# A change to a kernel

A Trainium2 kernel in Tile. Each change is traced through the code before it is run; then its result is given, and at the end why.

## The inputs

From the reference program:

~~~python
D_MODEL = 1024
BATCH = 1
SEQ = 512
DEPTH = 2
GRID_W = 64
CTX_LEN = 256
HEAD_DIM = 64
MIX_WIDTH = D_MODEL
NA_WIDTH = MIX_WIDTH // 4
NA_HEADS = NA_WIDTH // HEAD_DIM
NA_WIN_ROWS = 8
NA_WIN_COLS = 16
SSD_WIDTH = MIX_WIDTH // 2
SSD_HEADDIM = 64
SSD_HEADS = SSD_WIDTH // SSD_HEADDIM
SSD_GROUPS = 2
SSD_HEADS_PER_GROUP = SSD_HEADS // SSD_GROUPS
SSD_STATE = 128
SSD_CONV = 5
SSD_CHUNK = 128
SSD_CONV_CH = SSD_WIDTH + 2 * SSD_GROUPS * SSD_STATE
GQA_WIDTH = MIX_WIDTH - NA_WIDTH - SSD_WIDTH
GQA_Q_HEADS = GQA_WIDTH // HEAD_DIM
GQA_KV_HEADS = GQA_Q_HEADS // 2
GQA_REP = GQA_Q_HEADS // GQA_KV_HEADS
Q_BLOCK = 128
ROPE_THETA = 10000.0
ROPE_PAIRS = HEAD_DIM // 4
NA_IN = 3 * NA_WIDTH
SSD_IN = SSD_WIDTH + SSD_CONV_CH + 2 * SSD_HEADS
GQA_IN = GQA_WIDTH + 2 * GQA_KV_HEADS * HEAD_DIM
IN_WIDTH = NA_IN + SSD_IN + GQA_IN
FFN_HIDDEN = -(-(8 * D_MODEL) // (3 * 256)) * 256
EPS = 1e-6
kernel_name = 'hybrid_na_ssd_gqa_dit_block'
def setup_inputs(seed: int = 0) -> dict:
    key = jax.random.key(seed)
    ks = jax.random.split(key, 26)
    f32 = jnp.float32
    L = DEPTH
    def nrm(k, shape, scale):
        return jax.random.normal(k, shape, f32) * scale
    dt0 = jnp.exp(jax.random.uniform(ks[12], (L, 2, SSD_HEADS), f32, math.log(1e-3), math.log(1e-1)))
    return {
        'x': nrm(ks[0], (BATCH, SEQ, D_MODEL), 1.0),
        'c': nrm(ks[1], (BATCH, D_MODEL), 1.0),
        'ctx': nrm(ks[2], (BATCH, CTX_LEN, D_MODEL), 1.0),
        'c_ctx': nrm(ks[3], (D_MODEL,), 1.0),
        'mod_w': nrm(ks[4], (L, D_MODEL, 6 * D_MODEL), 0.5 * D_MODEL ** -0.5),
        'mod_b': nrm(ks[5], (L, 6 * D_MODEL), 0.01),
        'norm_attn_w': 1.0 + nrm(ks[6], (L, D_MODEL), 0.05),
        'norm_ffn_w': 1.0 + nrm(ks[7], (L, D_MODEL), 0.05),
        'w_in': nrm(ks[8], (L, D_MODEL, IN_WIDTH), D_MODEL ** -0.5),
        'na_rpb': nrm(ks[9], (L, NA_HEADS, 2 * NA_WIN_ROWS - 1, 2 * NA_WIN_COLS - 1), 0.1),
        'ssd_conv_w': nrm(ks[10], (L, SSD_CONV, SSD_CONV_CH), SSD_CONV ** -0.5),
        'ssd_conv_b': nrm(ks[11], (L, SSD_CONV_CH), 0.01),
        'ssd_dt_bias': dt0 + jnp.log(-jnp.expm1(-dt0)),
        'ssd_a_log': jnp.log(jax.random.uniform(ks[13], (L, 2, SSD_HEADS), f32, 1.0, 16.0)),
        'ssd_d': 1.0 + nrm(ks[14], (L, SSD_HEADS), 0.05),
        'ssd_norm_w': 1.0 + nrm(ks[15], (L, SSD_WIDTH), 0.05),
        'q_norm_w': 1.0 + nrm(ks[16], (L, HEAD_DIM), 0.05),
        'k_norm_w': 1.0 + nrm(ks[17], (L, HEAD_DIM), 0.05),
        'w_out': nrm(ks[18], (L, MIX_WIDTH, D_MODEL), MIX_WIDTH ** -0.5),
        'ffn_w_gate': nrm(ks[19], (L, D_MODEL, FFN_HIDDEN), D_MODEL ** -0.5),
        'ffn_w_up': nrm(ks[20], (L, D_MODEL, FFN_HIDDEN), D_MODEL ** -0.5),
        'ffn_w_down': nrm(ks[21], (L, FFN_HIDDEN, D_MODEL), FFN_HIDDEN ** -0.5),
        'final_norm_w': 1.0 + nrm(ks[22], (D_MODEL,), 0.05),
    }
def setup_inputs(seed=0):
    import zlib
    import numpy as np
    out = dict(_drawn_inputs(seed))
    spreads = {}
    factors = {'mod_b': 3.386,
     'na_rpb': 35.344,
     'ssd_conv_b': 8.0,
     'ssd_d': 5.556,
     'ssd_norm_w': 3.674,
     'q_norm_w': 8.0,
     'k_norm_w': 8.0,
     'norm_ffn_w': 2.699}
    for name, (base, spread) in spreads.items():
        noise = np.random.default_rng([zlib.crc32(name.encode()), seed]).standard_normal(out[name].shape)
        drawn = base * np.exp(spread * noise) if base else spread * noise
        out[name] = __import__('jax').numpy.asarray(drawn.astype(out[name].dtype))
    for name, factor in factors.items():
        out[name] = (out[name] * factor).astype(out[name].dtype)
    return out
~~~

## The kernel

This version passes the check below. Parts that the changes do not touch are left out, as marked.

~~~python
import math
from contextlib import ExitStack
import concourse.bass as bass
import concourse.tile as tile
from concourse import mybir
from concourse._compat import with_exitstack
F32 = mybir.dt.float32
F32R = mybir.dt.float32r
AF = mybir.ActivationFunctionType
ALU = mybir.AluOpType
AX = mybir.AxisListType
P = 128
D = 1024
KB = 8
NX = 512
NC = 256
NT = NX + NC
# ... lines 18 to 21 left out
def hybrid_kernel(ctx: ExitStack, tc: tile.TileContext, a, out, dbg=None):
    nc = tc.nc
    dbg = dbg or {}
    cst = ctx.enter_context(tc.tile_pool(name="cst", bufs=1))
    sb = ctx.enter_context(tc.tile_pool(name="sb", bufs=1))
    ps = ctx.enter_context(tc.tile_pool(name="ps", bufs=1, space=bass.MemoryType.PSUM))
    dr = ctx.enter_context(tc.tile_pool(name="dr", bufs=1, space=bass.MemoryType.DRAM))
    uid = [0]
    def nm(s):
        uid[0] += 1
# ... lines 32 to 44 stand in the diff
        return T(sb, "MB", 2, list(shape), dt)
    def mc(shape, dt=F32):
        return T(sb, "MC", 1, list(shape), dt)
    def sa(shape=(P, 256), dt=F32):
        return T(sb, "SA", 2, list(shape), dt)
    def sb_(shape=(P, 256), dt=F32):
        return T(sb, "SB", 2, list(shape), dt)
    def tiny(n):
        return T(sb, "tiny", 16, [P, n]) if n <= 16 else T(sb, "tiny96", 4, [P, n])
    def ps_s():
        return T(ps, "S", 2, [P, 1024])
    def ps_t():
# ... lines 57 to 70 stand in the diff
    V.memset(mhalf, -0.5)
    def load_consts():
        ncol = a["cpk1"].shape[1]
        c1 = cst.tile([P, ncol], F32, name="c1", tag="c1")
        nc.scalar.dma_start(c1, a["cpk1"])
        nrow = a["crow"].shape[1]
        c2 = cst.tile([P, nrow], F32, name="c2", tag="c2")
        nc.scalar.dma_start(c2, a["crow"].to_broadcast([P, nrow]))
        pos = [0, 0]
# ... lines 80 to 93 left out
        for l in range(L):
            V.tensor_scalar_mul(r["convw"][l], r["convw"][l], 0.5)
            V.tensor_scalar_mul(r["convb"][l], r["convb"][l], 0.5)
            V.tensor_scalar_mul(r["qnw"][l], r["qnw"][l], 0.125)
            S.activation(r["alog"][l], r["alog"][l], AF.Exp)
            V.tensor_scalar_mul(r["alog"][l], r["alog"][l], -1.0)
        return r
    cs = cst.tile([P, KB, 32], F32, name="cs", tag="cs")
    V.memset(cs, 0.0)
    sg0 = tiny(16)
# ... lines 104 to 155 stand in the diff
        res = []
        for i in range(2):
            c = which * 2 + i
            t = cst.tile([P, 4, 2], F32, name=f"sc{l}_{c}", tag=f"sc{l}_{c}")
            V.scalar_tensor_tensor(
                t, modT[l][c], 1.0, nw[:, 4 * i : 4 * i + 4].unsqueeze(2).to_broadcast([P, 4, 2]),
# ... lines 162 to 165 left out
    def rsqrt_small(ssq, n, inv):
        v = tiny(n)
        V.tensor_scalar(out=v, in0=ssq, scalar1=inv, scalar2=EPS, op0=ALU.mult, op1=ALU.add)
        y = tiny(n)
        G.tensor_tensor(out=y, in0=v, in1=mhalf[:, 0:n], op=ALU.pow)
        t = tiny(n)
        V.tensor_tensor(t, y, y, ALU.mult)
        V.tensor_tensor(t, t, v, ALU.mult)
        V.tensor_scalar(out=t, in0=t, scalar1=-0.5, scalar2=1.5, op0=ALU.mult, op1=ALU.add)
        r = tiny(n)
        V.tensor_tensor(r, y, t, ALU.mult)
        return r
    def parts(ntok):
        return [(0, 0, NX)] + ([(1, NX, NT)] if ntok > NX else [])
    def split(hi, lo, src, scale=None):
        if scale is None:
            S.activation(hi, src, AF.Copy)
            V.tensor_tensor(lo, src, hi.bitcast(F32), ALU.subtract)
        else:
            S.activation(hi, src, AF.Copy, scale=scale)
            V.scalar_tensor_tensor(lo, src, scale, hi.bitcast(F32), ALU.mult, ALU.subtract)
    def make_h(l, xT, rstd, ntok, shi, sc):
# ... lines 188 to 194 left out
        hh, hl = [], []
        for d in range(KB):
            t1 = ma([P, NT]) if d % 2 else mb([P, NT])
            hi = slot(HT[d], F32R)
            lo = slot(HT[8 + d], F32R)
# ... lines 200 to 211 left out
        return hh, hl
    def load_w(src, n):
        raw = T(sb, "wr", 2, [P, n])
        nc.sync.dma_start(raw, src)
        hi = T(sb, "wh", 3, [P, n], F32R)
        lo = T(sb, "wl", 3, [P, n], F32R)
# ... lines 218 to 225 stand in the diff
                for c0, c1 in segs:
                    PE.matmul(
                        pt[:, c0:c1], lhsT=w, rhs=xx[:, c0:c1],
                        start=(k == 0 and i == 0), stop=(k == nk - 1 and i == 2),
                    )
    def proj_as(pt, ws, n, kper, xh, xl, t):
        for k in range(KB):
            wh, wl = ws[k // kper]
            o = (k % kper) * n
            h0, l0 = (z[k][:, t * P : (t + 1) * P] for z in (xh, xl))
            for i, (s, w) in enumerate(((h0, wh), (h0, wl), (l0, wh))):
                PE.matmul(
                    pt[:, 0:n], lhsT=s, rhs=w[:, o : o + n],
                    start=(k == 0 and i == 0), stop=(k == KB - 1 and i == 2),
                )
# ... lines 241 to 254 stand in the diff
        return r
    def attn(Q, K1, K2, Vt, xk, kts, qcols, t2s, ydst):
# ... lines 257 to 264 stand in the diff
            for i, K in enumerate((K1, K2)):
                if xk:
                    PE.matmul(
                        st[:, o0:512], lhsT=Q[:, q0 : q0 + P], rhs=K[:, xk[0] : xk[1]], start=(i == 0), stop=(i == 1)
                    )
                PE.matmul(st[:, 512:768], lhsT=Q[:, q0 : q0 + P], rhs=K[:, 512:768], start=(i == 0), stop=(i == 1))
# ... lines 271 to 317 left out
    def load_tok(tb):
        src = a["x"][tb * P : (tb + 1) * P, :] if tb < 4 else a["ctx"][(tb - 4) * P : (tb - 3) * P, :]
        pt = ps_s()
# ... lines 321 to 333 left out
    C = load_consts()
    mod_b, naw, nfw = C["mod_b"], C["naw"], C["nfw"]
    convb, ssdnw = C["convb"], C["ssdnw"]
    convw = [t.rearrange("p (b j) -> p b j", j=5) for t in C["convw"]]
    dtb, alog, dsk, qnw, knw = (C[k] for k in ("dtb", "alog", "dsk", "qnw", "knw"))
    mU, mL, mSL, mSU = (C["masks"][:, i * P : (i + 1) * P] for i in range(4))
# ... lines 340 to 355 stand in the diff
        xsegs = [(0, NX)]
        asegs = [(0, NX), (NX, NT)]
        osegs = xsegs if last else asegs
        ntt = ntok // P
        sc1 = scale_tiles(l, 1, naw[l])
        hh, hl = make_h(l, xT, rstd, NT, 0, sc1)
# ... lines 362 to 368 left out
        def spill(pt, n, name, scale, perm):
            hi = ma([P, NT], F32R)
            lo = mb([P, NT], F32R)
            if perm:
                pr_ = [(0, 512)] + ([(512, n)] if n > 512 else [])
            else:
                pr_ = [(0, n)]
            for c0, c1 in pr_:
                sv, hv, lv = pt[:, c0:c1], hi[:, c0:c1], lo[:, c0:c1]
                if perm and c0 == 0:
                    sv = sv.rearrange("p (r c) -> p c r", c=64)
                    hv, lv = (z.rearrange("p (c r) -> p c r", r=8) for z in (hv, lv))
                if scale == 1.0:
                    split(hv, lv, sv)
                else:
                    split(hv, lv, sv, scale)
            r = []
            for t in (hi, lo):
                d = dr.tile([P, NT], F32, name=nm(name), tag=nm(name))
                nc.sync.dma_start(d[:, 0:n], t[:, 0:n].bitcast(F32))
                r.append(d)
            return r
# ... lines 391 to 406 stand in the diff
            proj_ws(pt, w[0], w[1], hh, hl, KB, asegs)
            t = mb([P, NT])
            S.activation(
                t[:, 0:512].rearrange("p (c r) -> p c r", r=8), pt[:, 0:512].rearrange("p (r c) -> p c r", c=64),
                AF.Copy,
            )
            S.activation(t[:, 512:768], pt[:, 512:768], AF.Copy)
            for i in range(2):
                pt = ps_t()
                for k in range(3):
                    PE.transpose(pt[:, k * P : (k + 1) * P], t[:, (3 * i + k) * P : (3 * i + k + 1) * P], ident)
                src = pt[:, 0:384].rearrange("p (t j c) -> p t j c", t=3, j=2)
# ... lines 419 to 431 stand in the diff
                rp = a["rpb"][l, h]
                for i, r0 in enumerate((32, 16, 0)):
# ... lines 434 to 440 stand in the diff
                if half < 2:
                    t2 = st["t2"]
                    yv = ydr[b][pr0 : pr0 + 64, 0:512].rearrange("p (r c) -> p r c", c=64)
                    attn(
                        st["q"], st["k"][0], st["k"][1], vsel, (128 * half, 128 * half + 384),
                        [half, half + 1, half + 2, 4, 5], [256 * half, 256 * half + 128],
                        [t2[:, half, :], t2[:, half + 1, :]], yv[:, :, 32 * half : 32 * half + 32],
                    )
                else:
                    attn(
# ... lines 451 to 499 stand in the diff
                    vt[:, t % 3, :, 0:64], vt[:, t % 3, :, 64:128],
# ... lines 501 to 553 stand in the diff
            cp = ma()
            wid = 512 if conly else 770
            G.memset(cp[:, 0:2], 0.0)
            G.memset(cp[:, 514:516], 0.0)
            S.activation(cp[:, 2:514], pt[:, 0:512], AF.Copy)
# ... lines 559 to 561 left out
            ac = mb()
            V.tensor_scalar(
                out=ac[:, 0:wid], in0=cp[:, 0:wid], scalar1=convw[l][:, b, 0:1], scalar2=convb[l][:, b : b + 1],
                op0=ALU.mult, op1=ALU.add,
            )
            for j in range(1, 5):
                V.scalar_tensor_tensor(
                    ac[:, 0:wid], cp[:, j : j + wid], convw[l][:, b, j : j + 1], ac[:, 0:wid], ALU.mult, ALU.add
# ... lines 570 to 582 stand in the diff
                    for k in range(3):
                        t = 3 * i + k
                        PE.transpose(pt[:, k * P : (k + 1) * P], o[:, t * P : (t + 1) * P], ident)
                    src = pt[:, 0:384].rearrange("p (t c) -> p t c", c=P)
                    if b < 4:
                        dst = xs[b // 2][i][:, :, (b % 2) * P : (b % 2) * P + P]
                    else:
                        dst = Bs[b - 4][:, 3 * i : 3 * i + 3, :]
                    S.activation(dst, src, AF.Copy)
            else:
                CT[b - 6] = o
        zsp = [dr.tile([P, 6, 256], F32, name=nm("zsp"), tag=nm("zsp")) for _ in range(2)]
# ... lines 595 to 616 stand in the diff
        s1 = tiny(96)
        s2 = tiny(96)
        V.tensor_scalar_mul(tmp, fl(dtr), -1.0)
        V.tensor_tensor(tmp, fl(dtr), tmp, ALU.min)
        S.activation(e1, tmp, AF.Exp)
# ... lines 622 to 625 left out
        V.tensor_scalar(out=tmp, in0=s2, scalar1=2.0 / 17, scalar2=2.0 / 15, op0=ALU.mult, op1=ALU.add)
        for kk in (13, 11, 9, 7, 5, 3, 1):
# ... lines 628 to 635 left out
        EX = T(sb, "EX", 1, [P, 5, 6, 16])
        S.activation(EX.rearrange("p a c h -> p (a c h)"), pd[:, 0:480], AF.Exp)
        tdt = T(sb, "tdt", 1, [P, 6, 16])
        V.tensor_tensor(tdt[:, :, 0:8], dtv[:, :, 0:8], EX[:, 2, :, 0:8], ALU.mult)
        V.tensor_tensor(tdt[:, :, 8:16], dtv[:, :, 8:16], EX[:, 3, :, 8:16], ALU.mult)
# ... lines 641 to 647 stand in the diff
            return xs[g][c // 3][:, c % 3, :].rearrange("p (h q) -> p h q", q=64)
        def diag(c, g):
            h0 = 4 * g
            ua = ma([P, 4, P])
            la = mb([P, 4, P])
# ... lines 653 to 674 left out
            py = pd[:, 256:512]
# ... lines 676 to 683 left out
            V.tensor_tensor(ydst, py, ydst, ALU.add)
        fo = [4, 5, 0, 1, 2, 3]
        bo = [5, 4, 3, 2, 1, 0]
# ... lines 687 to 703 stand in the diff
                    yof = yo.rearrange("p h q -> p (h q)")
                    for g in range(2):
                        G.tensor_tensor(out=ysl(g, c), in0=ysl(g, c), in1=yof[:, g * 256 : g * 256 + 256], op=ALU.add)
                if i < 5:
                    xe = ma([P, 8, 64])
                    for g in range(2):
                        G.tensor_tensor(
# ... lines 711 to 717 stand in the diff
                            rhs=xe[:, 4 * g : 4 * g + 4, :], start=True, stop=True,
                        )
# ... lines 720 to 791 stand in the diff
                V.scalar_tensor_tensor(
                    xT[d][:, c0:c1], pt[:, c0:c1], mod_ap(l, which, d, v), xT[d][:, c0:c1], ALU.mult, ALU.add
                )
            if sqacc:
# ... lines 796 to 798 left out
                else:
                    sq = mb([P, NT])
                    S.activation(sq[:, 0:ntok], xT[d][:, 0:ntok], AF.Square)
                    V.tensor_tensor(acc[:, 0:ntok], acc[:, 0:ntok], sq[:, 0:ntok], ALU.add)
        def rstd_from_acc():
            pq = ps_sm()
            for tb in range(ntt):
                PE.matmul(
                    pq[:, tb : tb + 1], lhsT=acc[:, tb * P : (tb + 1) * P], rhs=ones[:, 0:1], start=True, stop=True
                )
            return rsqrt_small(pq[:, 0:ntt], ntt, 1.0 / D)
# ... lines 810 to 822 stand in the diff
            gh, gl_ = [], []
# ... lines 824 to 830 stand in the diff
                w = load_w(a["w_up"][l, j].rearrange("p k c -> p (k c)"), 1024)
                pu = ps_s()
# ... lines 833 to 855 stand in the diff
        for i in range(2):
            pt = ps_t()
            for d in range(4):
                PE.transpose(pt[:, d * P : (d + 1) * P], xT[4 * i + d][:, t * P : (t + 1) * P], ident)
            o = (ma if i == 0 else mb)([P, 512])
            V.scalar_tensor_tensor(o, pt, rstd[:, t : t + 1], fw[i], ALU.mult, ALU.mult)
            nc.sync.dma_start(out[t * P : (t + 1) * P, i * 512 : i * 512 + 512], o)
def _layout(inp):
# ... lines 864 to 873 left out
    cols = [wi[:, :, 128 * i : 128 * i + 128] for i in range(6)]
# ... lines 875 to 885 left out
    dr = np.arange(8)[None, None, :] - (q % 8)[:, None, None] + 7
# ... lines 887 to 891 left out
    r["w_up"] = blk(g["ffn_w_up"], 8, 22)
    r["w_down"] = blk(g["ffn_w_down"], 22, 8)
# ... lines 894 to 900 stand in the diff
    per += list(g["ssd_conv_w"].reshape(2, 5, 8, 128).transpose(0, 3, 2, 1).reshape(2, 128, 40))
    per += list(chan(g["ssd_conv_b"], 8)) + list(chan(g["ssd_norm_w"], 4))
    per += [
        (i[:, None] <= i[None, :]).astype(f), (i[:, None] >= i[None, :]).astype(f),
        (i[:, None] > i[None, :]).astype(f), (i[:, None] < i[None, :]).astype(f),
    ]
    for c0, k0 in ((0, 0), (16, 0), (48, 16)):
        qc = c0 + i // 8
        cs = np.clip(qc - 8, 0, 48)
# ... lines 910 to 915 left out
    ac = (t % 64).astype(f)[:, None] * fr[None, :]
# ... lines 917 to 937 left out
~~~

## The check

Each version is built for the chip and then run in the instruction-level simulator with its race detector on. The run must end, and the outputs must be finite and agree with the reference within bounds. A version can fail by a data race, a semaphore race, a deadlock, NaN or inf, wrong values, a read of memory that it has not written, or a refusal by the build. The simulator fills memory that was never written with NaN and refuses most reads of bytes that still belong to an earlier tile. Tile gives a tile its slot at its first write; tiles of one tag take their slots in the order in which the code first writes them, while other ready work may be reordered; a deadlock over slots is found when the kernel is built.

## Change 1, to the kernel above

~~~diff
--- before.py
+++ after.py
@@ -32,13 +32,12 @@
         return f"{s}_{uid[0]}"
     def T(pool, tag, bufs, shape, dt=F32):
         return pool.tile(shape, dt, tag=tag, bufs=bufs, name=nm(tag))
-    XT = ["XF", "XF", "XB", "XB", "K1", "K1", "K2", "K2"]
-    HT = ["HY"] * 4 + ["HQ"] * 2 + ["HG", "HS"] + ["PH"] * 4 + ["PL"] * 4
-    BUFS = {t: (XT + HT).count(t) for t in XT + HT}
+    XT = ["KA", "KB", "QN", "QN", "AHa", "ALa", "AHb", "ALb"]
+    HT = ["HS"] * 4 + ["HZ"] * 4 + ["HA"] * 4 + ["HG"] * 4
+    GT = ["GV"] * 4 + ["GX"] * 4 + ["GB"] * 2 + ["GT"] * 2 + ["GC"] * 2 + ["GK"] * 2
+    BUFS = {t: (XT + HT + GT).count(t) for t in XT + HT + GT}
     def slot(tag, dt=F32, shape=(P, NT)):
         return T(sb, tag, BUFS[tag], list(shape), dt)
-    def gtile(shape=(P, NT), dt=F32):
-        return T(sb, "G", 16, list(shape), dt)
     def ma(shape=(P, 776), dt=F32):
         return T(sb, "MA", 2, list(shape), dt)
     def mb(shape=(P, 776), dt=F32):
@@ -57,14 +56,16 @@
         return T(ps, "PT", 2, [P, 512])
     def ps_sm():
         return T(ps, "sm", 2, [P, 512])
+    WB = {"wr": 2, "wh": 3, "wl": 3}
     V = nc.vector
     S = nc.scalar
     G = nc.gpsimd
     PE = nc.tensor
-    c0 = cst.tile([P, 144], F32, name="c0", tag="c0")
+    c0 = cst.tile([P, 146], F32, name="c0", tag="c0")
     nc.sync.dma_start(c0, a["cpk0"])
     ident = c0[:, 0:P]
     cv = c0[:, P : P + 16]
+    sel = c0[:, P + 16 : P + 18]
     ones = cst.tile([P, P], F32, name="ones", tag="ones")
     V.memset(ones, 1.0)
     mhalf = cst.tile([P, 64], F32, name="mhalf", tag="mhalf")
@@ -104,52 +105,33 @@
     S.activation(sg0, cv, AF.Silu)
     V.tensor_copy(cs[:, :, 0:2], sg0.rearrange("p (k v) -> p k v", v=2))
     modT = [[None] * 12 for _ in range(L)]
-    def mod_group(l, chunks):
-        n = len(chunks)
-        pm = ps_sm()
-        for k in range(KB):
-            for c2 in range(0, n, 2):
-                wt = T(sb, "wr", 2, [P, 2, 512])
-                cA, cB = chunks[c2], chunks[c2 + 1]
-                src = a["mod_w"][l, k * P : (k + 1) * P, :].rearrange("p (c n) -> p c n", n=512)
-                nc.sync.dma_start(wt, src[:, cA : cB + 1 : cB - cA, :])
-                for i in range(2):
-                    j = c2 + i
-                    PE.matmul(
-                        pm[32 * j : 32 * j + 32, :], lhsT=cs[:, k, :], rhs=wt[:, i, :],
-                        start=(k == 0), stop=(k == KB - 1), tile_position=(0, 32 * j),
-                    )
-                yield
-        R = 32 * n
-        ms = ma([P, 512])
-        V.tensor_copy(ms[:R], pm[:R])
-        pt = ps_t()
+    wtag = [0]
+    def mod_chunk(l, c):
+        pm = ps_s()
+        for i in range(4):
+            tag = ("wr", "wh", "wl")[wtag[0] % 3]
+            wtag[0] += 1
+            wt = T(sb, tag, WB[tag], [P, 2, 512])
+            src = a["mod_w"][l, i * 256 : (i + 1) * 256, c * 512 : (c + 1) * 512]
+            nc.sync.dma_start(wt, src.rearrange("(k p) n -> p k n", p=P))
+            for kk in range(2):
+                k = 2 * i + kk
+                j = k % 4
+                PE.matmul(
+                    pm[32 * j : 32 * j + 32, 0:512], lhsT=cs[:, k, :], rhs=wt[:, kk, :],
+                    start=(k < 4), stop=(k >= 4), tile_position=(0, 32 * j),
+                )
+        ms = T(sb, "MS", 1, [P, 512])
+        V.tensor_copy(ms, pm[:, 0:512])
+        pt = pm[:, 512:520]
         for s in range(4):
-            PE.transpose(pt[:, s * P : s * P + R], ms[:R, s * P : (s + 1) * P], ident[:R, :R])
-        ptv = pt.rearrange("p (s q) -> p s q", q=P)
-        for j, c in enumerate(chunks):
-            m = cst.tile([P, 4, 2], F32, name=f"mod{l}_{c}", tag=f"mod{l}_{c}")
-            V.tensor_tensor(
-                m, ptv[:, :, 32 * j : 32 * j + 2],
-                mod_b[l][:, 4 * c : 4 * c + 4].unsqueeze(2).to_broadcast([P, 4, 2]), ALU.add,
-            )
-            modT[l][c] = m
-    def chain(*gens):
-        for g_ in gens:
-            yield from g_
-    filler = [None]
-    def fill(n=1):
-        if filler[0] is None:
-            return
-        for _ in range(n):
-            try:
-                next(filler[0])
-            except StopIteration:
-                filler[0] = None
-                return
-    def drain_fill():
-        while filler[0] is not None:
-            fill()
+            PE.matmul(pt[:, 2 * s : 2 * s + 2], lhsT=ms[:, s * P : (s + 1) * P], rhs=sel, start=True, stop=True)
+        m = cst.tile([P, 4, 2], F32, name=f"mod{l}_{c}", tag=f"mod{l}_{c}")
+        V.tensor_tensor(
+            m, pt.rearrange("p (s v) -> p s v", v=2),
+            mod_b[l][:, 4 * c : 4 * c + 4].unsqueeze(2).to_broadcast([P, 4, 2]), ALU.add,
+        )
+        modT[l][c] = m
     def mod_ap(l, which, d, v):
         return modT[l][which * 2 + d // 4][:, d % 4, v : v + 1]
     def scale_tiles(l, which, nw):
@@ -218,8 +200,9 @@
         S.activation(hi, raw, AF.Copy)
         V.tensor_tensor(lo, raw, hi.bitcast(F32), ALU.subtract)
         return hi, lo
-    def proj_ws(pt, wh, wl, xh, xl, nk, segs, ka=0, kz=None):
-        for k in range(ka, nk if kz is None else kz):
+    def proj_ws(pt, wh, wl, xh, xl, nk, segs, ks=None):
+        order = ks or list(range(nk))
+        for k in order:
             w0 = wh[:, k * P : (k + 1) * P]
             w1 = wl[:, k * P : (k + 1) * P]
             for i, (w, xx) in enumerate(((w0, xh[k]), (w0, xl[k]), (w1, xh[k]))):
@@ -241,14 +224,14 @@
     def load_half(dst, src, r0, half, n):
         nc.sync.dma_start(dst[64 * half : 64 * half + 64, 0:n].bitcast(F32), src[r0 : r0 + 64, 0:n])
     def prep_q(src, r0, n):
-        Q = slot("HQ", F32R)
+        Q = slot("QN", F32R)
         for i in range(2):
             load_half(Q, src[i], r0, i, n)
         return Q
     def prep_k(src, r0):
         r = []
         for i in range(2):
-            K = slot("K1" if i == 0 else "K2", F32R)
+            K = slot("KA" if i == 0 else "KB", F32R)
             for hf in range(2):
                 load_half(K, src[i], r0, hf, NT)
             r.append(K)
@@ -257,8 +240,8 @@
         nkt = len(kts)
         nk = nkt * P
         nq = len(qcols) * P
-        ph = [slot("PH", F32R, (P, 3, 256)) for _ in range((nkt + 2) // 3)]
-        pl = [slot("PL", F32R, (P, 3, 256)) for _ in range((nkt + 2) // 3)]
+        ph = [slot("AH" + "ab"[i], F32R, (P, 3, 256)) for i in range((nkt + 2) // 3)]
+        pl = [slot("AL" + "ab"[i], F32R, (P, 3, 256)) for i in range((nkt + 2) // 3)]
         for qi, q0 in enumerate(qcols):
             st = ps_s()
             o0 = 512 - (xk[1] - xk[0]) if xk else 512
@@ -340,16 +323,26 @@
     nam = C["nam"].rearrange("p (i c) -> p i c", i=3)
     cosT = C["cosT"].rearrange("p (t c) -> p t c", t=4)
     sinT = C["sinT"].rearrange("p (t c) -> p t c", t=4)
-    for _ in mod_group(0, [0, 2]):
-        pass
+    mod_chunk(0, 0)
+    mod_chunk(0, 2)
     for tb in range(4, 6):
         load_tok(tb)
     ssq1 = tiny(6)
     V.tensor_tensor(ssq1, ssq0[:, 0:6], ssq0[:, 6:12], ALU.add)
     rstd = rsqrt_small(ssq1, 6, 1.0 / D)
-    for _ in mod_group(0, [1, 3]):
-        pass
-    filler[0] = chain(mod_group(0, [4, 5, 6, 7]), mod_group(0, [8, 9, 10, 11]))
+    mod_chunk(0, 1)
+    mod_chunk(0, 3)
+    def interleave(*gens):
+        total = max(n for n, _ in gens)
+        pos = [0] * len(gens)
+        for i in range(total):
+            for k, (n, g_) in enumerate(gens):
+                while pos[k] < n and pos[k] * total <= i * n:
+                    next(g_, None)
+                    pos[k] += 1
+        for n, g_ in gens:
+            for _ in g_:
+                pass
     for l in range(L):
         last = l == L - 1
         ntok = NX if last else NT
@@ -391,16 +384,14 @@
         first = [(wblk(i), ps_s(), osegs) for i in range(2)]
         for k in range(KB):
             for w, pt, segs in first:
-                proj_ws(pt, w[0], w[1], hh, hl, KB, segs, k, k + 1)
+                proj_ws(pt, w[0], w[1], hh, hl, KB, segs, [k])
         nqk = [spill(first[i][1], ntok, "nq", 0.125, True) for i in range(2)]
-        fill(2)
         for i in range(2, 4):
             w = wblk(i)
             pt = ps_s()
             proj_ws(pt, w[0], w[1], hh, hl, KB, asegs)
             nqk.append(spill(pt, NT, "nk", 1.0, True))
-            fill()
-        Vn = [[gtile([P, 3, 2, P], F32R) for _ in range(2)] for _ in range(2)]
+        Vn = [[slot("GV", F32R, (P, 3, 2, P)) for _ in range(2)] for _ in range(2)]
         for b in range(2):
             w = wblk(4 + b)
             pt = ps_s()
@@ -419,13 +410,12 @@
                 vt = Vn[b][i]
                 for j in range(2):
                     split(vt[:, :, j, 0:64], vt[:, :, j, 64:128], src[:, :, j, :])
-            fill()
         ydr = [dr.tile([P, NT], F32, name=nm("ydr"), tag=nm("ydr")) for _ in range(4)]
-        units_na = []
-        for h in range(4):
+        nhalf = 2 if last else 3
+        def na_head(h):
             b, j = h // 2, h % 2
             st = {}
-            def prep(h=h, b=b, j=j, st=st):
+            def prep():
                 st["q"] = prep_q(nqk[b], 64 * j, ntok)
                 st["k"] = prep_k(nqk[2 + b], 64 * j)
                 t2 = mc([P, 3, 48, 8])
@@ -434,7 +424,7 @@
                     nc.sync.dma_start(t2[:, i], rp[:, r0 : r0 + 48, :])
                 G.tensor_tensor(out=t2, in0=t2, in1=nam.unsqueeze(3).to_broadcast([P, 3, 48, 8]), op=ALU.add)
                 st["t2"] = t2.rearrange("p i c r -> p i (c r)")
-            def unit(half, b=b, j=j, st=st):
+            def unit(half):
                 def vsel(kt):
                     return Vn[b][kt // 3][:, kt % 3, j, :]
                 pr0 = 64 * j
@@ -451,49 +441,59 @@
                         st["q"], st["k"][0], st["k"][1], vsel, None, [4, 5], [512, 640], None,
                         ydr[b][pr0 : pr0 + 64, 512:768],
                     )
-            for half in range(2 if last else 3):
-                units_na.append((lambda p=prep, u=unit, half=half: ((p() if half == 0 else None), u(half))))
-        Vg = [gtile([P, 3, 2, P], F32R) for _ in range(2)]
+            prep()
+            for half in range(nhalf):
+                unit(half)
+                yield
+        Vg = [slot("GK", F32R, (P, 3, 2, P)) for _ in range(2)]
         dtr = T(sb, "dtr", 1, [P, 6, 16])
-        gqk = {}
-        def headnorm(pt, n, wvec, t, dst):
+        gkd = [dr.tile([P, NT], F32, name=nm("gk"), tag=nm("gk")) for _ in range(2)]
+        gqd = [dr.tile([2, P, NT], F32, name=nm("gq"), tag=nm("gq")) for _ in range(2)]
+        def headnorm(raw, n, wvec, t):
             nh = n // 64
-            sq = sa()
-            S.activation(sq[:, 0:n], pt[:, 0:n], AF.Square)
+            v3 = lambda ap: ap.rearrange("p (h c) -> p h c", c=64)
+            sq = sa()[:, 0:n]
+            G.tensor_tensor(out=sq, in0=raw, in1=raw, op=ALU.mult)
             ss = tiny(nh)
-            V.tensor_reduce(
-                out=ss, in_=sq[:, 0:n].rearrange("p (h c) -> p h c", c=64), op=ALU.add, axis=AX.X
-            )
+            V.tensor_reduce(out=ss, in_=v3(sq), op=ALU.add, axis=AX.X)
+            wb = wvec.unsqueeze(1).to_broadcast([P, nh, 64])
+            G.tensor_tensor(out=v3(raw), in0=v3(raw), in1=wb, op=ALU.mult)
             r = rsqrt_small(ss, nh, 1.0 / 64)
-            v3 = lambda ap: ap.rearrange("p (h c) -> p h c", c=64)
-            wb = wvec.unsqueeze(1).to_broadcast([P, nh, 64])
             rb = r.unsqueeze(2).to_broadcast([P, nh, 64])
-            q1 = sb_()
-            V.tensor_tensor(v3(q1[:, 0:n]), v3(pt[:, 0:n]), rb, ALU.mult)
-            if t >= 4:
-                G.tensor_tensor(out=v3(dst), in0=v3(q1[:, 0:n]), in1=wb, op=ALU.mult)
-                return
-            G.tensor_tensor(out=v3(q1[:, 0:n]), in0=v3(q1[:, 0:n]), in1=wb, op=ALU.mult)
-            cb = cosT[:, t, :].unsqueeze(1).to_broadcast([P, nh, 64])
-            G.tensor_tensor(out=v3(dst), in0=v3(q1[:, 0:n]), in1=cb, op=ALU.mult)
-            r1 = sq
-            v4 = lambda ap: ap.rearrange("p (h f s c) -> p h f s c", f=2, s=2, c=16)
-            sv = sinT[:, t, :].rearrange("p (f s c) -> p f s c", f=2, s=2)
-            for s in range(2):
-                G.tensor_tensor(
-                    out=v4(r1[:, 0:n])[:, :, :, s, :], in0=v4(q1[:, 0:n])[:, :, :, 1 - s, :],
-                    in1=sv[:, :, s, :].unsqueeze(1).to_broadcast([P, nh, 2, 16]), op=ALU.mult,
-                )
-            G.tensor_tensor(out=dst, in0=dst, in1=r1[:, 0:n], op=ALU.add)
+            if t < 4:
+                q1 = sb_()[:, 0:n]
+                cb = cosT[:, t, :].unsqueeze(1).to_broadcast([P, nh, 64])
+                G.tensor_tensor(out=v3(q1), in0=v3(raw), in1=cb, op=ALU.mult)
+                r1 = sq
+                v4 = lambda ap: ap.rearrange("p (h f s c) -> p h f s c", f=2, s=2, c=16)
+                sv = sinT[:, t, :].rearrange("p (f s c) -> p f s c", f=2, s=2)
+                for s in range(2):
+                    V.tensor_tensor(
+                        v4(r1)[:, :, :, s, :], v4(raw)[:, :, :, 1 - s, :],
+                        sv[:, :, s, :].unsqueeze(1).to_broadcast([P, nh, 2, 16]), ALU.mult,
+                    )
+                V.tensor_tensor(q1, q1, r1, ALU.add)
+            else:
+                q1 = raw
+            V.tensor_tensor(v3(raw), v3(q1), rb, ALU.mult)
+        def qk_out(raw, n, t, dst):
+            pt = ps_t()
+            for b in range(n // P):
+                PE.transpose(pt[:, b * P : (b + 1) * P], raw[:, b * P : (b + 1) * P], ident)
+            hi = T(sb, "qh", 1, [P, 256], F32R)[:, 0:n]
+            lo = T(sb, "ql", 1, [P, 256], F32R)[:, 0:n]
+            split(hi, lo, pt[:, 0:n])
+            for z, d in zip((hi, lo), dst):
+                dv = d[:, t * P : (t + 1) * P] if n == P else d[:, :, t * P : (t + 1) * P].rearrange("b p c -> p b c")
+                sv = z if n == P else z.rearrange("p (b c) -> p b c", b=2)
+                nc.sync.dma_start(dv, sv.bitcast(F32))
         def p_kv():
             wkv = []
             for i in range(3):
                 k0, k1 = 3 * i, min(3 * i + 3, 8)
                 wkv.append(load_w(a["w_kvdt"][l, :, k0:k1, :].rearrange("p k c -> p (k c)"), (k1 - k0) * 272))
-            pk = ps_s()
             for t in range(6):
-                fill()
-                pt = ps_t()
+                pt = ps_sm()
                 proj_as(pt, wkv, 272, 3, hh, hl, t)
                 vt = Vg[t // 3]
                 split(
@@ -501,53 +501,43 @@
                     pt[:, 128:256].rearrange("p (j c) -> p j c", j=2),
                 )
                 V.tensor_tensor(dtr[:, t, :], pt[:, 256:272], dtb[l], ALU.add)
-                kf = T(sb, "QF", 1, [P, 256])
-                headnorm(pt, P, knw[l], t, kf[:, 0:P])
-                PE.transpose(pk[:, t * P : (t + 1) * P], kf[:, 0:P], ident)
-            gqk["k"] = spill(pk, NT, "gk", 1.0, False)
+                raw = T(sb, "QF", 1, [P, 256])[:, 0:P]
+                S.activation(raw, pt[:, 0:P], AF.Copy)
+                headnorm(raw, P, knw[l], t)
+                qk_out(raw, P, t, gkd)
+                yield
         def p_q():
             wq = [load_w(a["w_q"][l, i].rearrange("p k c -> p (k c)"), 1024) for i in range(2)]
-            pq = [ps_s() for _ in range(2)]
             for t in range(ntt):
-                fill()
-                pt = ps_t()
+                pt = ps_sm()
                 proj_as(pt, wq, 256, 4, hh, hl, t)
-                qf = T(sb, "QF", 1, [P, 256])
-                headnorm(pt, 256, qnw[l], t, qf)
-                for b in range(2):
-                    PE.transpose(pq[b][:, t * P : (t + 1) * P], qf[:, b * P : (b + 1) * P], ident)
-            for b in range(2):
-                gqk[b] = spill(pq[b], ntok, "gq", 1.0, False)
-        units_gq = []
-        gst = {}
-        for h in range(4):
-            g, j = h // 2, h % 2
-            def prepg(h=h, g=g, j=j):
-                gst["q", h] = prep_q(gqk[g], 64 * j, ntok)
+                raw = T(sb, "QF", 1, [P, 256])
+                S.activation(raw, pt[:, 0:256], AF.Copy)
+                headnorm(raw, 256, qnw[l], t)
+                qk_out(raw, 256, t, gqd)
+                yield
+        def gqa():
+            for h in range(4):
+                g, j = h // 2, h % 2
+                Q = prep_q([z[g] for z in gqd], 64 * j, ntok)
                 if j == 0:
-                    gst["k", g] = prep_k(gqk["k"], 64 * g)
-            def unitg(half, h=h, g=g, j=j):
+                    K1, K2 = prep_k(gkd, 64 * g)
+                pr0 = 64 * j
                 def vsel(kt):
                     return Vg[kt // 3][:, kt % 3, g, :]
-                pr0 = 64 * j
-                K1, K2 = gst["k", g]
-                if half < 2:
-                    attn(
-                        gst["q", h], K1, K2, vsel, (0, 512), list(range(6)), [256 * half, 256 * half + 128], None,
-                        ydr[2 + g][pr0 : pr0 + 64, 256 * half : 256 * half + 256],
-                    )
-                else:
-                    attn(
-                        gst["q", h], K1, K2, vsel, None, [4, 5], [512, 640], None,
-                        ydr[2 + g][pr0 : pr0 + 64, 512:768],
-                    )
-            for half in range(2 if last else 3):
-                units_gq.append((lambda p=prepg, u=unitg, half=half: ((p() if half == 0 else None), u(half))))
-        xs = [[gtile([P, 3, 256]) for _ in range(2)] for _ in range(2)]
+                for half in range(nhalf):
+                    if half < 2:
+                        attn(
+                            Q, K1, K2, vsel, (0, 512), list(range(6)), [256 * half, 256 * half + 128], None,
+                            ydr[2 + g][pr0 : pr0 + 64, 256 * half : 256 * half + 256],
+                        )
+                    else:
+                        attn(Q, K1, K2, vsel, None, [4, 5], [512, 640], None, ydr[2 + g][pr0 : pr0 + 64, 512:768])
+                    yield
+        xs = [[slot("GX", F32, (P, 3, 256)) for _ in range(2)] for _ in range(2)]
         Bs, BT, CT = [None] * 2, [None] * 2, [None] * 2
         def p_xbc(b):
             conly = last and b >= 6
-            fill()
             w = wblk(6 + b)
             pt = ps_s()
             proj_ws(pt, w[0], w[1], hh, hl, KB, xsegs if conly else asegs)
@@ -570,13 +560,13 @@
                 )
             th = cp
             S.activation(th[:, 0:wid], ac[:, 0:wid], AF.Tanh)
-            o = gtile() if b >= 4 else ac
+            o = ac if b < 4 else slot("GT" if b < 6 else "GC")
             V.scalar_tensor_tensor(o[:, 0:512], th[:, 0:512], 1.0, ac[:, 0:512], ALU.add, ALU.mult)
             if not conly:
                 V.scalar_tensor_tensor(o[:, 512:768], th[:, 514:770], 1.0, ac[:, 514:770], ALU.add, ALU.mult)
             if b < 6:
                 if b >= 4:
-                    Bs[b - 4] = gtile([P, 6, P])
+                    Bs[b - 4] = slot("GB", F32, (P, 6, P))
                     BT[b - 4] = o
                 for i in range(2):
                     pt = ps_t()
@@ -595,22 +585,30 @@
         def p_z(g):
             wz = [load_w(a["w_z"][l, g, i].rearrange("p k c -> p (k c)"), 1024) for i in range(2)]
             for t in range(ntt):
-                fill()
-                pt = ps_t()
+                pt = ps_sm()
                 proj_as(pt, wz, 256, 4, hh, hl, t)
                 th = sa()
                 S.activation(th, pt[:, 0:256], AF.Tanh, scale=0.5)
                 V.scalar_tensor_tensor(th, th, 1.0, pt[:, 0:256], ALU.add, ALU.mult)
                 nc.sync.dma_start(zsp[g][:, t, :], th)
-        p_kv()
-        p_q()
-        for b in range(8):
-            p_xbc(b)
-        p_z(0)
-        p_z(1)
-        drain_fill()
+                yield
+        def projections():
+            for _ in p_kv():
+                yield
+            for b in range(8):
+                p_xbc(b)
+                yield
+            for _ in p_q():
+                yield
+            for g in range(2):
+                for _ in p_z(g):
+                    yield
+        interleave(
+            (4 * nhalf, (None for h in range(4) for _ in na_head(h))),
+            (14 + 3 * ntt, projections()),
+        )
         dtv = T(sb, "dtv", 1, [P, 6, 16])
-        dA = slot("HG", F32, (P, 6, 16))
+        dA = T(sb, "dA", 1, [P, 6, 16])
         fl = lambda t: t.rearrange("p c h -> p (c h)")
         tmp = tiny(96)
         e1 = tiny(96)
@@ -641,7 +639,7 @@
         def hb(ap, w):
             return ap.unsqueeze(2).to_broadcast([P, ap.shape[1], w])
         ych = list(range(ntt))
-        y = [[slot("HY").rearrange("p (t c) -> p t c", c=256) for _ in range(2)] for _ in range(2)]
+        y = [[slot("GV").rearrange("p (t c) -> p t c", c=256) for _ in range(2)] for _ in range(2)]
         def ysl(g, c):
             return y[g][c // 3][:, c % 3, :]
         def xsl(g, c):
@@ -687,17 +685,17 @@
         hst = [None]
         def step(i):
             hs = hst[0]
-            nhs = [slot(t)[:, 0:512] for t in ("XF", "XB")] if i < 5 else None
+            nhs = [slot("HS")[:, 0:512] for _ in range(2)] if i < 5 else None
             for dd, order in enumerate((fo, bo)):
                 c = order[i]
                 if i > 0 and c in ych:
-                    py = ps_sm()
+                    py = ps_t()
                     for g in range(2):
                         PE.matmul(
                             py[:, g * 256 : g * 256 + 256], lhsT=CT[g][:, c * P : (c + 1) * P],
                             rhs=hs[dd][:, g * 256 : g * 256 + 256], start=True, stop=True,
                         )
-                    yo = slot("HS", F32, (P, 8, 64))
+                    yo = mb([P, 8, 64])
                     V.tensor_tensor(
                         yo, py.rearrange("p (h q) -> p h q", q=64), hb(EX[:, dd, c, 8 * dd : 8 * dd + 8], 64), ALU.mult
                     )
@@ -711,7 +709,7 @@
                             out=xe[:, 4 * g : 4 * g + 4, :], in0=xsl(g, c),
                             in1=hb(tdt[:, c, 8 * dd + 4 * g : 8 * dd + 4 * g + 4], 64), op=ALU.mult,
                         )
-                    pst = ps_sm()
+                    pst = ps_t()
                     for g in range(2):
                         PE.matmul(
                             pst[:, g * 256 : g * 256 + 256], lhsT=Bs[g][:, c, :],
@@ -720,72 +718,104 @@
                     if i == 0:
                         S.activation(nhs[dd], pst, AF.Copy)
                     else:
-                        hd = T(sb, "HD", 1, [P, 8, 64])
+                        hd = mb([P, 8, 64])
                         V.tensor_tensor(
                             hd, hs[dd].rearrange("p (h q) -> p h q", q=64),
                             hb(EX[:, 4, c, 8 * dd : 8 * dd + 8], 64), ALU.mult,
                         )
                         V.tensor_tensor(nhs[dd], pst, hd.rearrange("p h q -> p (h q)"), ALU.add)
             hst[0] = nhs
-        units_s = []
-        for i in range(6):
-            if i < len(ych):
+        zt = []
+        yh, yl = [None] * 8, [None] * 8
+        def load_z():
+            for g in range(2):
+                for i in range((ntt + 2) // 3):
+                    n = min(3, ntt - 3 * i)
+                    t = slot("HZ").rearrange("p (t c) -> p t c", c=256)
+                    nc.sync.dma_start(t[:, 0:n, :], zsp[g][:, 3 * i : 3 * i + n, :])
+                    zt.append(t)
+        def y_tiles():
+            tg = ["GX"] * 4 + ["GB"] * 2 + ["GT"] * 2
+            for b in range(4):
+                yh[2 + b], yl[2 + b] = slot(tg[2 * b], F32R), slot(tg[2 * b + 1], F32R)
+        def cols(t, c0, c1):
+            return t.rearrange("p (t c) -> p t c", c=P)[:, c0 : c1 + 1 : c1 - c0, :]
+        def finish(c0, c1):
+            if yh[2] is None:
+                y_tiles()
+            nz = (ntt + 2) // 3
+            ssy = tiny(4)
+            for i, c in enumerate((c0, c1)):
                 for g in range(2):
-                    units_s.append(lambda i=i, g=g: diag(ych[i], g))
-        for i in range(6):
-            units_s.append(lambda i=i: step(i))
-        streams = [units_na, units_s, units_gq]
-        total = max(len(u) for u in streams)
-        pos = [0] * 3
-        for i in range(total):
-            for k, u in enumerate(streams):
-                while pos[k] < len(u) and pos[k] * total <= i * len(u):
-                    u[pos[k]]()
-                    pos[k] += 1
-        for k, u in enumerate(streams):
-            assert pos[k] == len(u)
-        zt = [[slot("PH").rearrange("p (t c) -> p t c", c=256) for _ in range(2)] for _ in range(2)]
-        for g in range(2):
-            for i in range((ntt + 2) // 3):
-                n = min(3, ntt - 3 * i)
-                nc.sync.dma_start(zt[g][i][:, 0:n, :], zsp[g][:, 3 * i : 3 * i + n, :])
-        ssy = tiny(12)
-        for g in range(2):
-            for i in range((ntt + 2) // 3):
-                n = min(3, ntt - 3 * i)
-                V.scalar_tensor_tensor(
-                    y[g][i][:, 0:n, :], y[g][i][:, 0:n, :], 0.5, zt[g][i][:, 0:n, :], ALU.mult, ALU.mult
-                )
-        for c in ych:
+                    yy = ysl(g, c)
+                    V.scalar_tensor_tensor(yy, yy, 0.5, zt[g * nz + c // 3][:, c % 3, :], ALU.mult, ALU.mult)
+                    sq = sa()
+                    S.activation(sq, yy, AF.Square, accum_out=ssy[:, 2 * g + i : 2 * g + i + 1])
+            ss2 = tiny(2)
+            V.tensor_tensor(ss2, ssy[:, 0:2], ssy[:, 2:4], ALU.add)
+            ry = rsqrt_small(ss2, 2, 1.0 / 512)
+            for i, c in enumerate((c0, c1)):
+                for g in range(2):
+                    S.activation(ysl(g, c), ysl(g, c), AF.Copy, scale=ry[:, i : i + 1])
             for g in range(2):
-                sq = sa()
-                S.activation(sq, ysl(g, c), AF.Square, accum_out=ssy[:, 6 * g + c : 6 * g + c + 1])
-        ss6 = tiny(6)
-        V.tensor_tensor(ss6[:, 0:ntt], ssy[:, 0:ntt], ssy[:, 6 : 6 + ntt], ALU.add)
-        ry = rsqrt_small(ss6[:, 0:ntt], ntt, 1.0 / 512)
-        for c in ych:
-            for g in range(2):
-                G.tensor_scalar(
-                    out=ysl(g, c), in0=ysl(g, c), scalar1=ry[:, c : c + 1], scalar2=1.0, op0=ALU.mult, op1=ALU.mult
-                )
-        yh, yl = [None] * 8, [None] * 8
-        for b in range(4):
-            src = ma([P, NT]) if b % 2 else mb([P, NT])
+                pt = ps_t()
+                for bb in range(2):
+                    for i, c in enumerate((c0, c1)):
+                        PE.transpose(
+                            pt[:, bb * 256 + i * P : bb * 256 + (i + 1) * P], ysl(g, c)[:, bb * P : (bb + 1) * P], ident
+                        )
+                for bb in range(2):
+                    b = 2 * g + bb
+                    split(
+                        cols(yh[2 + b], c0, c1), cols(yl[2 + b], c0, c1),
+                        pt[:, bb * 256 : bb * 256 + 256].rearrange("p (t c) -> p t c", c=P),
+                        ssdnw[l][:, b : b + 1],
+                    )
+        def y_in(b):
+            src = mc([P, NT])
             nc.sync.dma_start(src[:, 0:ntok], ydr[b][:, 0:ntok])
             k = b if b < 2 else b + 4
-            yh[k], yl[k] = gtile(dt=F32R), gtile(dt=F32R)
+            tag = "HA" if b < 2 else "HG"
+            yh[k], yl[k] = slot(tag, F32R), slot(tag, F32R)
             split(yh[k][:, 0:ntok], yl[k][:, 0:ntok], src[:, 0:ntok])
-        for b in range(4):
-            pt = ps_s()
-            for t in range(ntt):
-                PE.transpose(pt[:, t * P : (t + 1) * P], ysl(b // 2, t)[:, (b % 2) * P : (b % 2) * P + P], ident)
-            k = 2 + b
-            yh[k], yl[k] = gtile(dt=F32R), gtile(dt=F32R)
-            split(yh[k][:, 0:ntok], yl[k][:, 0:ntok], pt[:, 0:ntok], ssdnw[l][:, b : b + 1])
+        def ssd():
+            load_z()
+            if not last:
+                for c in (4, 5):
+                    for g in range(2):
+                        diag(c, g)
+                        yield
+            for i in range(6):
+                step(i)
+                yield
+                if i == 1 and not last:
+                    finish(4, 5)
+                    yield
+                for c in {0: (0, 3), 2: (1, 2)}.get(i, ()):
+                    for g in range(2):
+                        diag(c, g)
+                        yield
+                if i == 4:
+                    finish(1, 2)
+                    yield
+            finish(0, 3)
+            yield
+        def extra():
+            y_in(0)
+            y_in(1)
+            yield
+            todo = [(1, c) for c in range(4, 12)] if last else [(0, c) for c in range(4, 12)] + [(1, c) for c in range(4)]
+            for z in todo:
+                mod_chunk(*z)
+                yield
+        interleave((4 * nhalf, gqa()), (17 if last else 22, ssd()), (9 if last else 13, extra()))
+        y_in(2)
+        y_in(3)
         xT = [slot(t) for t in XT]
         for d in range(KB):
             nc.sync.dma_start(xT[d][:, 0:ntok], xsp[d][:, 0:ntok])
         acc = None
+        korder = [0, 1, 2, 3, 4, 5, 6, 7]
         def residual(d, pt, which, sqacc):
             nonlocal acc
             for v, c0, c1 in parts(ntok):
@@ -810,13 +840,11 @@
         for d in range(KB):
             w = load_w(a["w_out"][l, d].rearrange("p k c -> p (k c)"), 1024)
             pt = ps_s()
-            proj_ws(pt, w[0], w[1], yh, yl, KB, osegs)
+            proj_ws(pt, w[0], w[1], yh, yl, KB, osegs, korder)
             residual(d, pt, 2, True)
         sc2 = scale_tiles(l, 4, nfw[l])
         rstd = rstd_from_acc()
         hh, hl = make_h(l, xT, rstd, ntok, 3, sc2)
-        if not last:
-            filler[0] = chain(*(mod_group(1, z) for z in ([0, 2, 1, 3], [4, 5, 6, 7], [8, 9, 10, 11])))
         j0 = 0
         groups = [8, 7, 7]
         for gi, ng in enumerate(groups):
@@ -824,7 +852,6 @@
             for j in range(j0, j0 + ng):
                 w = load_w(a["w_gate"][l, j].rearrange("p k c -> p (k c)"), 1024)
                 pg = ps_s()
-                fill()
                 proj_ws(pg, w[0], w[1], hh, hl, KB, osegs)
                 sg = ma([P, NT])
                 S.activation(sg[:, 0:ntok], pg[:, 0:ntok], AF.Silu)
@@ -833,23 +860,20 @@
                 proj_ws(pu, w[0], w[1], hh, hl, KB, osegs)
                 gg = mb([P, NT])
                 V.tensor_tensor(gg[:, 0:ntok], pu[:, 0:ntok], sg[:, 0:ntok], ALU.mult)
-                hi = gtile(dt=F32R)
-                lo = gtile(dt=F32R)
+                hi = slot(GT[2 * (j - j0)], F32R)
+                lo = slot(GT[2 * (j - j0) + 1], F32R)
                 split(hi[:, 0:ntok], lo[:, 0:ntok], gg[:, 0:ntok])
                 gh.append(hi)
                 gl_.append(lo)
-                fill()
             fin = gi == len(groups) - 1
             for d in range(KB):
                 w = load_w(a["w_down"][l, d, :, j0 : j0 + ng, :].rearrange("p k c -> p (k c)"), ng * P)
                 pt = ps_s()
-                fill()
                 proj_ws(pt, w[0], w[1], gh, gl_, ng, osegs)
                 residual(d, pt, 5, fin)
             j0 += ng
-        drain_fill()
         rstd = rstd_from_acc()
-    fw = [gtile([P, 512]) for _ in range(2)]
+    fw = [slot(GT[i])[:, 0:512] for i in range(2)]
     for i in range(2):
         nc.scalar.dma_start(fw[i], a["fnw"][:, i * 512 : i * 512 + 512].to_broadcast([P, 512]))
     for t in range(4):
@@ -894,7 +918,8 @@
     r["fnw"] = g["final_norm_w"].reshape(1, 1024)
     i = np.arange(128)
     c_all = np.stack([g["c"][0].reshape(8, 128), g["c_ctx"].reshape(8, 128)], -1).transpose(1, 0, 2).reshape(128, 16)
-    r["cpk0"] = c(np.concatenate([(i[:, None] == i[None, :]).astype(f), c_all], 1))
+    sel = (i[:, None] % 32 == np.arange(2)[None, :]).astype(f)
+    r["cpk0"] = c(np.concatenate([(i[:, None] == i[None, :]).astype(f), c_all, sel], 1))
     per = []
     for k, n in (("mod_b", 48), ("norm_attn_w", 8), ("norm_ffn_w", 8)):
         per += list(chan(g[k], n))
~~~

### Trace

1. Hunks in order, no judgement.
   - Slot tags: `XT`, `HT` and a new `GT` replace XF/XB/K1/K2/HY/HQ/HG/HS/PH/PL/G. `BUFS` gives KA 1, KB 1, QN 2, AHa/ALa/AHb/ALb 1 each, HS/HZ/HA/HG 4 each, GV 4, GX 4, GB/GT/GC/GK 2 each.
   - `c0` grows to 146 columns with `sel`; `WB` lists weight buffers.
   - `mod_chunk` replaces `mod_group`, using S, wr/wh/wl and a new MS tag; the fillers go.
   - `proj_ws` takes a list of k. `prep_q`, `prep_k` and `attn` take new tags.
   - `interleave` is added; NA heads and projections become generators.
   - `headnorm` is reordered; `qk_out` (PT, qh, ql) writes `gkd`, `gqd`.
   - xs go to GX, Bs to GB, BT to GT, CT to GC, Vg to GK, Vn and then y to GV; `dA` has its own tag.
   - `step` uses HS, PT, MB; `finish`, `y_tiles`, `load_z`, `y_in`, `ssd`, `extra` are new.
   - FFN tiles and `fw` take `GT`; the host layout adds `sel`.

2. `mod_chunk`. For i=0..3 and kk=0..1, k runs 0..7 and j=k%4. The first four matmuls have `start=(k < 4)` at partitions 32j; k=4..7 add onto the same four quadrants. The Trainium skill's PSUM page states that the zero region is one bank by the quadrants written, so a start in one quadrant leaves the other three alone. `sel` is 1 where p%32 equals v, so contracting `ms` over 128 partitions sums the four partial rows. `pt = pm[:, 512:520]` lies in the second bank of the S tile, and its four products are single matmuls, so clearing bits there loses nothing. `sel` arrives with `cpk0`, whose host array has 128+16+2=146 columns. Closed.

3. Space. Slots: 8+16+16=40, the same as before. Added: MS 2048, qh and ql 1024 each, dA 384, c0 8 bytes; removed HD 2048. Growth is about 2.4 KiB. The printed tags come to roughly: slots 120 KiB, weights 32, MA and MB 12.1, constants about 10, the rest about 19, near 194 KiB against about 208. Hidden lines keep this from being exact, but nothing points to a refusal. PSUM: S 2x2, PT 2, sm 2 banks, 8 in all.

4. First interleave. Layer 0: NA yields 4*3=12, projections 6+8+6+12=32, matching `14 + 3 * ntt`. Do the generators share single buffers across a yield? `p_kv` holds three wh and three wl slots across yields, but `na_head` loads no weights and `p_xbc` starts only after `p_kv` ends. QF, qh and ql are finished with inside one step. K tiles of head h+1 are written after the last unit of head h. Closed.

5. `headnorm`: the weight and rotation are applied before the row factor `rb`, which is linear, so the order is harmless; `sq` is reused as `r1` after the reduce read it. GpSimd operands include `raw`, `sq`, `q1`, all SBUF; the PSUM copy is made first by `S.activation(raw, ...)`. `gqd` is [2, P, NT], written per b and read as `z[g]`. Closed.

6. SSD order. fo=[4,5,0,1,2,3], bo=[5,4,3,2,1,0]. Step 1 adds to c=5 and 4, whose diags come first. Step 2 adds to 0 and 3, diags after step 0. Steps 3 and 4 add to 1,2 and 2,1, diags after step 2. Step 5 adds to 3 and 0. So `finish(4, 5)` after step 1, `finish(1, 2)` after step 4 and `finish(0, 3)` after step 5 read complete sums. The count 22 exceeds the 21 yields; `next(g_, None)` absorbs it. HS: two new tiles per step over four slots, and step i's tiles are last read in step i+1. Values close.

7. Slots of the tiles `finish` writes. `y_tiles` gives `tg = ["GX"] * 4 + ["GB"] * 2 + ["GT"] * 2`, so yh[2], yl[2], yh[3], yl[3] need all four GX slots, and yh[4], yl[4] both GB slots. Who holds them? xs are the four GX tiles and Bs the two GB tiles. In layer 0 the call is `if i == 1 and not last: finish(4, 5)`, after step 1. Later in the code, step 2 reads `xsl(g, c)` for c=0,3; diag reads chunks 1,2 after step 2 (its operand lines are partly left out); step 4 (i<5) reads c=2 and c=1, which lie in xs[g][0]. Bs are read by the `pst` matmul in steps 2, 3 and 4. So the splits of `finish(4, 5)` cannot take their slots until code after them has run.

8. Does reordering rescue this? Steps 2 to 4 do not depend on yh by data, so they may go ahead where their resources allow. The resource to test is PT, two bufs. `finish(4, 5)` allocates `pt = ps_t()` for g=0 and g=1, and the transposes need only `ysl` and `ident`. In code order these two PT tiles are first written before any PT tile of step 2, so both slots belong to them. They are released only once the splits have read them.
   - g=0 pt waits for splits into yh[2], yl[2], yh[3], yl[3]: all four GX slots, so every xs must be finished.
   - g=1 pt waits for splits into GB and GT: both Bs must be finished.
   - Step 2 needs `py = ps_t()` and `pst = ps_t()`, which come later in the PT order and find no slot.

9. Can xs be released without `pst`? The xe products read xs on GpSimd and need no PSUM, but they write `ma([P, 8, 64])`, tag MA with two bufs. Each xe is read by the `pst` matmul, so it holds its MA slot until PT is free. Step 2 makes two xe tiles, which fill MA at most; step 3's xe, and step 4's, which still read xs[g][0], never get a slot. Bs need the `pst` matmuls themselves. The cycle is complete: PT -> splits -> GX/GB slots -> xe and pst of steps 2 to 4 -> PT. The interleaved `gqa` and `extra` work releases no xs or Bs, so no order escapes.

10. Layer 1: `finish(1, 2)` comes after step 4 and its diags; step 5 has i<5 false and so reads neither xs nor Bs. That path has no such cycle, but layer 0 comes first.

11. Remaining places. `y_in(0)` and `y_in(1)` take HA slots, free after the projections; `y_in(2)` and `y_in(3)` take HG after the interleave. FFN tiles use `GT[2*(j-j0)]` up to index 15 for eight blocks, each slot once per group, with the down projection before the next group. `korder` is plain 0..7. Nothing else fails.

12. Weighing: the arithmetic closes in every hunk traced, and space appears to fit. The certain fault is the layer 0 `finish(4, 5)`, whose output tiles share tags with xs and Bs that steps 2 to 4 still read, while its two transposed tiles hold both PT buffers those steps need. It depends on no timing, and a slot cycle is found at the build. The forecast is a deadlock.

Verdict before the run: it deadlocks (chance of passing: 6 in 100).

### Result

The version deadlocked.

~~~text
DeadlockException: Deadlock detected!
Tile MA_912_4384 (needed by I-4386, InstTensorTensor from kernel.py::651) is waiting for a slot of tag 'MA' of pool 'sb' (bufs=2); all of that tag's slots are held by MA_898_4334, MA_903_4350.
Tile XFB_952_4550 (needed by I-4551, InstTensorTensor from kernel.py::671) is waiting for a slot of tag 'XFB' of pool 'sb' (bufs=2); all of that tag's slots are held by XFB_917_4399, XFB_946_4522.
Tile KA_1108_5131 (needed by I-5139, InstDMACopy from kernel.py::816) is waiting for a slot of tag 'KA' of pool 'sb' (bufs=1); all of that tag's slots are held by KA_875_4249.
Tile KB_1109_5132 (needed by I-5140, InstDMACopy from kernel.py::816) is waiting for a slot of tag 'KB' of pool 'sb' (bufs=1); all of that tag's slots are held by KB_876_4252.
Tile QN_1110_5133 (needed by I-5141, InstDMACopy from kernel.py::816) is waiting for a slot of tag 'QN' of pool 'sb' (bufs=2); all of that tag's slots are held by QN_874_4246, QN_996_4717.
Tile GB_858_4195 (needed by I-4242, InstActivation from kernel.py::167) is waiting for a slot of tag 'GB' of pool 'sb' (bufs=2); all of that tag's slots are held by GB_366_1905, GB_393_2055.
Tile GX_856_4193 (needed by I-4235, InstActivation from kernel.py::167) is waiting for a slot of tag 'GX' of pool 'sb' (bufs=4); all of that tag's slots are held by GX_168_872, GX_170_874, GX_854_4191, GX_855_4192.
Tile PT_884_4271 (needed by I-4272, InstMatmult from kernel.py::276) is waiting for a slot of tag 'PT' of pool 'ps' (bufs=2); all of that tag's slots are held by PT_872_4228, PT_873_4237.
Tile pr_935_4473 (needed by I-4474, InstActivation from kernel.py::268) is waiting for a slot of tag 'pr' of pool 'sb' (bufs=3); all of that tag's slots are held by pr_883_4267, pr_888_4291, pr_930_4449.
Tile S_965_4605 (needed by I-4606, InstMatmult from kernel.py::253) is waiting for a slot of tag 'S' of pool 'ps' (bufs=2); all of that tag's slots are held by S_933_4465, S_961_4590.
[cut]
~~~

## Trying a fix

Steps 7 to 9 found it: PT_884 waits on PT_872 and PT_873, GX_856 and GB_858 wait on tiles still in use, and MA_912 waits likewise. The message is cut. `finish(4, 5)` must follow step 4's last reads; the trigger is its guard `i == 1`.

~~~diff
--- before.py
+++ after.py
@@ -789,7 +789,4 @@
                 step(i)
                 yield
-                if i == 1 and not last:
-                    finish(4, 5)
-                    yield
                 for c in {0: (0, 3), 2: (1, 2)}.get(i, ()):
                     for g in range(2):
@@ -797,4 +794,7 @@
                         yield
                 if i == 4:
+                    if not last:
+                        finish(4, 5)
+                        yield
                     finish(1, 2)
                     yield
~~~

After `step(4)` no later code reads xs or Bs, and the last `diag` is past, so GX, GB and GT are released by earlier code and the PT tiles of `finish` drain. Chunks 4 and 5 are already complete, and the yield count stays 21. The new place adds no tile. What remains is a slot cycle or wrong value that the deadlock hid; both seem less likely than a pass. Chance of passing: 80 in 100.

The patched version passed the check.

The pass confirms that the patched version has no slot cycle and that space and values hold for this input; it was not run on a chip. The patch cures the fault and gives up the overlap of `finish(4, 5)` with steps 2 to 4. The cause's "`finish(4, 5)` must follow step 4's last reads" holds only for these tags: `y_tiles` could instead take tags whose readers end with the projections, if the tiles that now reuse those tags were moved elsewhere.

## Why change 1 failed

The deciding rule is the stated one on slots: a tile gets its slot at its first write, in code order within a tag, so work that comes early in the code must not wait for later readers that themselves need slots which that work holds.

Before the change the order itself protected these lines. The tiles for `yh` and `yl` were allocated after all the streams had ended, when no step or diag still had to read xs or Bs.

On a chip. The build stops while the instructions are being ordered, so no program exists and nothing reaches a chip.

The trace in hindsight. The forecast was right. Steps 7 to 9 decided it. Step 9 names step 3's xe as the blocked MA user; the tile that waits is likely an earlier user, the `ua` of a diag after step 2, and attention's PT tile likely stands ahead of step 2's. Both only lengthen the same cycle. Step 3 rests partly on left-out lines, as does step 7 for what diag reads. The result settled the slot cycle; the patched version's pass then bore out that the space suffices and that the values agree, though it tested no hunk alone.

To carry over. When work is moved earlier among interleaved streams and its outputs reuse tags of live inputs, list every later reader of those inputs and check that the shared PSUM and scratch slots those readers need are not held by the work waiting for the outputs.
